# A change to a kernel

A Trainium2 kernel in raw Bass. Each change is traced through the code before it is run; then its result is given, and at the end why.

## The inputs

From the reference program:

~~~python
D_MODEL = 1024
BATCH = 1
SEQ = 256
DEPTH = 1
DEC_BATCH = 8
DEC_SEQ = 1
PAST_LEN = 2048
PAGE_SIZE = 128
A_WIDTH = D_MODEL // 2
A_HEADS = 8
A_HEAD_DIM = A_WIDTH // A_HEADS
B_WIDTH = D_MODEL - A_WIDTH
B_GROUPS = 8
MIX_WIDTH = A_WIDTH + B_WIDTH
IN_WIDTH = 2 * A_WIDTH + 3 * B_WIDTH
CHUNK = 128
CONV_W = 3
N_MEM = 256
X_HEADS = 4
X_HEAD_DIM = D_MODEL // X_HEADS
N_EXPERTS = 32
TOP_K = 4
D_EXPERT = D_MODEL
SWIGLU_LIMIT = 7.0
SWIGLU_ALPHA = 1.702
MOE_BLOCK = 128
EPS = 1e-5
kernel_name = "hybrid_spatialgate_shortconv_memxattn_moe_step"
_drawn_inputs = setup_inputs
def setup_inputs(seed: int = 0) -> dict:
    key = jax.random.key(seed)
    ks = jax.random.split(key, 32)
    f32 = jnp.float32
    nrm = lambda k, shape, s: jax.random.normal(k, shape, f32) * s
    gain = lambda k, shape: 1.0 + 0.05 * jax.random.normal(k, shape, f32)
    return {
        "x_prompt": nrm(ks[0], (BATCH, SEQ, D_MODEL), 1.0),
        "x_sample": nrm(ks[1], (DEC_BATCH, DEC_SEQ, D_MODEL), 1.0),
        "mem_prompt": nrm(ks[2], (BATCH, N_MEM, D_MODEL), 1.0),
        "cache_mem_k": nrm(ks[3], (DEPTH, DEC_BATCH, N_MEM, X_HEADS, X_HEAD_DIM), 1.0),
        "cache_mem_v": nrm(ks[4], (DEPTH, DEC_BATCH, N_MEM, X_HEADS, X_HEAD_DIM), 1.0),
        "state_conv": nrm(ks[5], (DEPTH, DEC_BATCH, CONV_W - 1, B_WIDTH), 1.0),
        "g_mix": gain(ks[6], (DEPTH, D_MODEL)),
        "w_in": nrm(ks[7], (DEPTH, D_MODEL, IN_WIDTH), D_MODEL ** -0.5),
        "g_v": gain(ks[8], (DEPTH, A_HEADS, A_HEAD_DIM)),
        "w_spatial": nrm(ks[9], (DEPTH, A_HEADS, CHUNK, CHUNK), CHUNK ** -0.5),
        "b_spatial": gain(ks[10], (DEPTH, A_HEADS, CHUNK)),
        "w_conv": nrm(ks[11], (DEPTH, CONV_W, B_WIDTH), CONV_W ** -0.5),
        "w_out": nrm(ks[12], (DEPTH, MIX_WIDTH, D_MODEL), MIX_WIDTH ** -0.5),
        "g_xattn": gain(ks[13], (DEPTH, D_MODEL)),
        "g_mem": gain(ks[14], (DEPTH, D_MODEL)),
        "w_q": nrm(ks[15], (DEPTH, D_MODEL, D_MODEL), D_MODEL ** -0.5),
        "w_k": nrm(ks[16], (DEPTH, D_MODEL, D_MODEL), D_MODEL ** -0.5),
        "w_v": nrm(ks[17], (DEPTH, D_MODEL, D_MODEL), D_MODEL ** -0.5),
        "w_xo": nrm(ks[18], (DEPTH, D_MODEL, D_MODEL), D_MODEL ** -0.5),
        "g_moe": gain(ks[19], (DEPTH, D_MODEL)),
        "w_router": nrm(ks[20], (DEPTH, D_MODEL, N_EXPERTS), D_MODEL ** -0.5),
        "b_router": nrm(ks[21], (DEPTH, N_EXPERTS), 0.01),
        "w_gate_up": nrm(ks[22], (DEPTH, N_EXPERTS, D_MODEL, 2 * D_EXPERT), D_MODEL ** -0.5),
        "b_gate_up": nrm(ks[23], (DEPTH, N_EXPERTS, 2 * D_EXPERT), 0.02),
        "w_down": nrm(ks[24], (DEPTH, N_EXPERTS, D_EXPERT, D_MODEL), D_EXPERT ** -0.5),
        "b_down": nrm(ks[25], (DEPTH, N_EXPERTS, D_MODEL), 0.02),
        "g_final": gain(ks[26], (D_MODEL,)),
    }
def setup_inputs(seed=0):
    import zlib
    import numpy as np
    out = dict(_drawn_inputs(seed))
    spreads = {}
    factors = {'g_xattn': 4.064, 'b_gate_up': 6.075, 'b_down': 7.036, 'b_router': 3.082}
    for name, (base, spread) in spreads.items():
        noise = np.random.default_rng([zlib.crc32(name.encode()), seed]).standard_normal(out[name].shape)
        drawn = base * np.exp(spread * noise) if base else spread * noise
        out[name] = __import__('jax').numpy.asarray(drawn.astype(out[name].dtype))
    for name, factor in factors.items():
        out[name] = (out[name] * factor).astype(out[name].dtype)
    return out
~~~

## The kernel

This version passes the check below. Parts that the changes do not touch are left out, as marked.

~~~python
from contextlib import ExitStack
import numpy as np
import concourse.bass as bass
from concourse import mybir
from concourse.alu_op_type import AluOpType as ALU
ACT = mybir.ActivationFunctionType
F32 = mybir.dt.float32
I32 = mybir.dt.int32
AX = mybir.AxisListType
P = 128
D = 1024
KT = D // P
NP_ = 256
NS = 8
T = NP_ + NS
TT = 3
NMEM = 256
HEADS = 4
NE = 32
TOPK = 4
SLOTS = 64
RING = 12
SLOT = 2048
UNITS = 6
RING_UNITS = 8
STEP_AT = [4, 10, 16, 22]
ROWS_GU = 2
ROWS_DN = 4
EPS = 1e-5
LIMIT = 7.0
ALPHA = 1.702
PARAM_WIDTH = [("g_mix", 8), ("g_xattn", 8), ("g_mem", 8), ("g_moe", 8), ("g_final", 8), ("g_v", 4),
               ("w_conv", 12), ("w00", 4), ("state", 64), ("b_sp", 512), ("router", 256), ("b_router", 32),
               ("b_gu", 512)]
PARAM_AT = {}
# ... lines 36 to 39 left out
NPARAM = _at
NGAIN = PARAM_AT["g_v"][0]
IN_CHUNKS = [2, 3, 0, 1, 4, 5, 8, 9, 6, 7]
FRONT_CHUNKS = ([("w_k", c) for c in range(4)] + [("w_v", c) for c in range(4)]
# ... lines 44 to 46 left out
NF = len(FRONT_CHUNKS)
CHUNK_AT = {key: n for n, key in enumerate(FRONT_CHUNKS)}
FIRST_PARTS = [(0, 2), (2, 4), (4, 8)]
GROUPS = ([("k", 0), ("k", 1), ("k", 2), "mem_ssq"] + [("k", m) for m in range(3, 8)]
# ... lines 51 to 55 left out
          + [("out", m) for m in range(8)] + [("q", 0), "ssq1"] + [("q", m) for m in range(1, 8)]
          + [("s", t, h) for t in range(2) for h in range(2)] + ["sS"] + [("pT", h) for h in range(4)]
          + [("o", m) for m in range(4)] + ["pST"] + [("o", m) for m in range(4, 8)] + ["oS", "oST"] + [("xo", m) for m in range(8)]
          + ["lg", "ssq2", "lgT"] + [("htok", n) for n in range(6)] + ["rank", ("ga", 0), "gT", "free", ("ga", 1)])
G = {name: n for n, name in enumerate(GROUPS)}
NG = len(GROUPS)
CONSTS = 10
Y_PARTS = [(0, 2), (2, 4), (4, 6), (6, 7), (7, 8)]
def build(nc, x_t, mem_t, w_k, w_v, w_in, w_out, w_q, w_xo, kc, vc, w_gu, w_dn, params, ws_t,
# ... lines 65 to 67 left out
    with ExitStack() as ctx:
        def sb(name, shape, dt=F32):
            return ctx.enter_context(nc.sbuf_tensor(name, shape, dt))
        def sem(name):
            return ctx.enter_context(nc.semaphore(name))
# ... lines 73 to 77 left out
        before = sb("before", [P, P])
# ... lines 79 to 89 left out
        rank = sb("rank", [P, TT, NE])
# ... lines 91 to 93 left out
        def view(at, *shape):
            n = int(np.prod(shape))
            v = arena[:, at:at + n]
            if len(shape) == 2:
                v = v.rearrange("p (a b) -> p a b", a=shape[0])
            elif len(shape) == 3:
                v = v.rearrange("p (a b c) -> p a b c", a=shape[0], b=shape[1])
            elif len(shape) == 4:
                v = v.rearrange("p (a b c d) -> p a b c d", a=shape[0], b=shape[1], c=shape[2])
            return v
# ... lines 104 to 107 left out
        at = 20 * T
# ... lines 109 to 146 left out
        lg = small[:, 384:480].rearrange("p (a b) -> p a b", a=TT)
# ... lines 148 to 161 left out
        at = 20 * T
        h_tok = [view(at, D), view(at + D, D), h_last]
        unit_at = [sq_at - 4 * SLOT, sq_at - 2 * SLOT]
        assert at + 2 * D <= unit_at[0]
        at = sq_at + 2 * T
        p_hot = view(at, TT, 2 * SLOTS)
# ... lines 168 to 170 left out
        xg = [view(at, KT, 2 * SLOTS), view(h_at, KT, 2 * SLOTS)]
# ... lines 172 to 179 left out
        g_hot = view(sq_at, 2, T)
        assert 2 * T <= KT * T
        ps = ctx.enter_context(nc.psum_tensor("ps", [P, 8, 512], F32))
        def bank(name):
            return ps[:, G[name] % 8, :]
        def par_of(name):
            a, b = PARAM_AT[name]
            return par[:, a:b]
# ... lines 188 to 195 left out
        x_in, gains_in, par_in, ws_in, bdn_in = (
            sem(n) for n in ("x_in", "gains_in", "par_in", "ws_in", "bdn_in"))
        mem_in = [sem(f"mem_in{n}") for n in range(3)]
        landed = [sem(f"landed{n}") for n in range(RING)]
        unit_landed = [sem(f"unit_landed{n}") for n in range(RING_UNITS)]
# ... lines 201 to 206 left out
        grp = sem("grp")
        emptied = sem("emptied")
# ... lines 209 to 247 left out
        p_built = sem("p_built")
        w_built = sem("w_built")
        rank_cut = sem("rank_cut")
        w_used = sem("w_used")
        gu_done = sem("gu_done")
        gu_copied = sem("gu_copied")
        t_done = sem("t_done")
        t_read = sem("t_read")
        g_ready = sem("g_ready")
# ... lines 257 to 263 left out
        side_filled = sem("side_filled")
        side_copied = sem("side_copied")
        c_filled = sem("c_filled")
        c_added = sem("c_added")
        final_ssq = sem("final_ssq")
        y_done = sem("y_done")
        rstd_spread = sem("rstd_spread")
        last_landed = sem("last_landed")
        block = ctx.enter_context(nc.Block())
        def front_free(eng, n):
            kind, c = FRONT_CHUNKS[n]
            if kind == "kc" and c < NS - 1:
                eng.wait_ge(kc_used, c + 1)
            elif kind == "vc" and c < NS - 1:
                eng.wait_ge(vc_used, c + 1)
            else:
                last = {"w_k": ("k", 2 * c + 1), "w_v": ("v", c, 1), "w_in": ("in", 2 * c + 1),
                        "w_out": ("out", 2 * c + 1), "w_q": ("q", 2 * c + 1), "w_xo": ("xo", 2 * c + 1),
                        "kc": "sS", "vc": "oS"}[kind]
                eng.wait_ge(grp, G[last] + 1)
        def unit_buffer(n):
            if n < 2:
                return arena[:, unit_at[n]:unit_at[n] + 2 * SLOT]
            s = (NF + 2 * (n - 2)) % RING
            return ring[:, s:s + 2, :].rearrange("p a n -> p (a n)")
        def columns(t, first):
            pairs = t[:].rearrange("p a (q c) -> p a q c", c=2)
            return pairs[:, :, bass.ds(first, 1), :].rearrange("p a q c -> p a (q c)")
        def hot(t):
            return t[:].rearrange("p a (e s) -> p a e s", e=2)
        @block.sync
        def _(sp):
# ... lines 296 to 307 left out
            def gate_up(expert, number, u):
                n = number % RING_UNITS
                rows = w_gu[bass.ds(expert, 1), 2 * u:2 * u + 2].rearrange("a k p n -> (a k p) n")
                src = rows.rearrange("(p j) n -> p (j n)", j=ROWS_GU)
                sp.dma_start(unit_buffer(n), src).then_inc(unit_landed[n], 16)
            def down_rows(expert, u):
                rows = w_dn[bass.ds(expert, 1), 4 * u:4 * u + 4].rearrange("a k p n -> (a k p) n")
                return rows.rearrange("(p j) n -> p (j n)", j=ROWS_DN)
            def down(expert, number, u):
                n = number % RING_UNITS
                sp.dma_start(unit_buffer(n), down_rows(expert, u)).then_inc(unit_landed[n], 16)
            def first_units(n):
                if n == 0:
                    sp.wait_ge(grp, G["sS"] + 1)
                    sp.wait_ge(mix_stored, 48)
                elif n == 1:
                    sp.wait_ge(grp, G[("o", 7)] + 1)
                    sp.wait_ge(kv_stored, 32)
                else:
                    front_free(sp, NF - RING + 2 * (n - 2))
                    front_free(sp, NF - RING + 2 * (n - 2) + 1)
                gate_up(n // 4, n, n % 4)
            def unit_free(e, n):
                if n == 0:
                    sp.wait_ge(w_used, e * 4 - 1)
                elif n == 1:
                    sp.wait_ge(d_done, e - 1)
                elif n == 5:
                    sp.wait_ge(gu_done, e + 1)
                else:
                    sp.wait_ge(w_used, e * 4 + n - 2)
            def step(e, i, expert, next_expert):
                for n in range(UNITS):
                    unit_free(e, n)
                    if n < 4:
                        gate_up(next_expert, STEP_AT[i] + n, n)
                    else:
                        down(expert, STEP_AT[i] + n, n - 4)
            for n in range(RING_UNITS):
                first_units(n)
            for u in range(2):
                sp.wait_ge(w_used, u + 1)
                down(0, RING_UNITS + u, u)
            sp.wait_ge(w_used, 3)
            gate_up(2, STEP_AT[1], 0)
            sp.wait_ge(gu_done, 1)
            gate_up(2, STEP_AT[1] + 1, 1)
            for n in range(2, UNITS):
# ... lines 356 to 393 left out
        def _(pool):
            counts = {}
            def step(ins, s=pool_step):
                counts[s.name] = counts.get(s.name, 0) + 1
                ins.then_inc(s, 1)
                pool.wait_ge(s, counts[s.name])
# ... lines 400 to 432 left out
            step(nc.gpsimd.memset(g_hot[:, 1, :], 0.0), late_zero)
            pool.wait_ge(grp, G[("xo", 7)] + 1)
            step(nc.gpsimd.memset(y_hot[:, 1, :], 0.0), late_zero)
            def build_w(first, number):
                nc.gpsimd.tensor_tensor(hot(w_hot), hot(p_hot), columns(gate, first).unsqueeze(3).to_broadcast([P, TT, 2, SLOTS]),
                                        ALU.mult).then_inc(w_built, 1)
                pool.wait_ge(w_built, number)
                nc.gpsimd.tensor_tensor(columns(rank, first), columns(rank, first),
                                        sixty4[:].unsqueeze(1).to_broadcast([P, TT, 2]), ALU.subtract).then_inc(rank_cut, 1)
                pool.wait_ge(rank_cut, number)
            pool.wait_ge(gate_ready, 1)
            pool.wait_ge(p_built, 1)
            build_w(0, 1)
            pool.wait_ge(grp, G[("ga", 1)] + 1)
            pool.wait_ge(iters_ready, 2)
            end = pool.value_load(iters[0:1, 0:1], min_val=8, max_val=40)
            with pool.Fori(0, end) as it:
                for part in range(2):
                    pair = it * 2 + part
                    first = (pair + 1) & 15
                    pool.wait_ge(side_filled, pair * 3 + 3)
                    pool.wait_ge(p_built, pair + 2)
                    build_w(first, pair + 2)
        @block.scalar
        def _(act):
# ... lines 458 to 460 left out
            def emptied_by(name):
                act.wait_ge(emptied, G[name] + 1)
            def root(name, v, mean_of=D):
                act.wait_ge(grp, G[name] + 1)
                ins = nc.scalar.activation(v, bank(name)[:, 0:v.shape[-1]], ACT.Sqrt, bias=eps[:], scale=1.0 / mean_of)
                ins.then_inc(std_ready, 1)
            for half in range(2):
                if half == 0:
# ... lines 469 to 538 left out
            act.wait_ge(late_zero, 3)
            act.dma_start(y_hot[0:NE, 1, :], b_down).then_inc(bdn_in, 16)
            act.wait_ge(iters_ready, 2)
            end = act.value_load(iters[0:1, 0:1], min_val=8, max_val=40)
            turns = act.value_load(iters[0:1, 1:2], min_val=7, max_val=39)
            act.wait_ge(emptied, NG)
            def copy_gate_up():
                nc.scalar.activation(gu_sb.rearrange("p (a b) -> p a b", a=2), ps[:, 0:2, :], ACT.Copy).then_inc(gu_copied, 1)
            def copy_gathered(tile, half):
                nc.scalar.activation(xg[tile][:, 4 * half:4 * half + 4, :], ps[:, 5, :].rearrange("p (a b) -> p a b", a=4),
                                     ACT.Copy).then_inc(side_copied, 1)
            def sigmoid():
                nc.scalar.activation(sig[:], tb[:, :, 0:SLOTS], ACT.Sigmoid, scale=ALPHA).then_inc(sig_ready, 1)
            def four_experts(it, final):
                for i in range(4):
                    e, pair = it * 4 + i, it * 2 + i // 2
                    if i % 2 == 0:
                        act.wait_ge(side_filled, pair * 3 + 3)
                        nc.scalar.activation(g_hot[:, i // 2, :], ps[:, 5, 0:T], ACT.Copy).then_inc(side_copied, 1)
                    if not (final and i == 3):
                        act.wait_ge(gu_done, e + 2)
                        act.wait_ge(t_done, e + 1)
                        copy_gate_up()
                    if not (final and i >= 2):
                        act.wait_ge(side_filled, pair * 3 + (5 if i % 2 else 4))
                        copy_gathered((i // 2) % 2 if i % 2 else 1 - i // 2, 1 - i % 2)
                    if not (final and i == 3):
                        act.wait_ge(g_ready, e + 2)
                        sigmoid()
                    act.wait_ge(d_done, e + 1)
                    row = SLOTS * (i % 2)
                    nc.scalar.activation(y_hot[row:row + 64, i // 2, 0:512], ps[0:64, 4, :], ACT.Copy).then_inc(y_left, 1)
            act.wait_ge(gu_done, 1)
            copy_gate_up()
            act.wait_ge(side_filled, 2)
            copy_gathered(1, 0)
            act.wait_ge(g_ready, 1)
            sigmoid()
            with act.Fori(0, turns) as it:
                four_experts(it, False)
            four_experts(turns, True)
            nc.scalar.activation(warm[:], eps[:], ACT.Sqrt)
            for m in range(KT):
                act.wait_ge(c_added, end * 16 + m + 2)
                nc.scalar.activation(h_fm[:, m, :], resid[:, m, :], ACT.Square).then_inc(sq_ready, 1)
            act.wait_ge(final_ssq, 1)
# ... lines 585 to 587 left out
        def _(dve):
            for credit in (t_read, c_added, y_right):
                dve.sem_inc(credit, 1)
            TTN, TS, STT = nc.vector.tensor_tensor, nc.vector.tensor_scalar, nc.vector.scalar_tensor_tensor
            copy = nc.vector.tensor_copy
            steps = [0]
            def link(ins):
                steps[0] += 1
                ins.then_inc(dve_step, 1)
                dve.wait_ge(dve_step, steps[0])
            def filled(name, width=512):
                dve.wait_ge(grp, G[name] + 1)
                return bank(name)[:, 0:width]
            def bc(v, axis, shape):
                return v.unsqueeze(axis).to_broadcast(shape)
            def add_squares(src, m, first_square):
                if m == 0:
                    return
                dve.wait_ge(sq_ready, first_square + m)
                a = src[:, 0, :] if m == 1 else ssum[:, 0:T]
                ins = TTN(ssum[:, 0:T], a, src[:, m, :], ALU.add)
                if m < KT - 1:
                    link(ins)
                else:
                    ins.then_inc(sum_ready, 1)
            def inverse(n, v):
                dve.wait_ge(std_ready, n)
                nc.vector.reciprocal(v, v).then_inc(rstd_ready, 1)
                dve.wait_ge(rstd_ready, n)
            def build_p(pair):
                slots = slot_no[:].unsqueeze(1).unsqueeze(1).to_broadcast([P, TT, 2, SLOTS])
                ranks = columns(rank, pair).unsqueeze(3).to_broadcast([P, TT, 2, SLOTS])
                TTN(hot(p_hot), slots, ranks, ALU.is_equal).then_inc(p_built, 1)
# ... lines 621 to 631 left out
            def mem_key(m):
                TTN(k_fm[:, m, :], filled(("k", m), NMEM), rstd[:, 0, 0:NMEM], ALU.mult).then_inc(emptied, 2 if m == 3 else 1)
# ... lines 634 to 647 left out
            def projected(m, n=1):
                TTN(proj[:, m, :], filled(("in", m), T), rstd[:, n, :], ALU.mult).then_inc(emptied, 1)
# ... lines 650 to 712 left out
            def normalise(n):
                dve.wait_ge(s_exp, n + 1)
                link(nc.vector.reciprocal(att_s[:, 2 * n:2 * n + 2], att_s[:, 2 * n:2 * n + 2]))
                for hh in range(2):
                    v = probs[:, n // 2, 2 * (n % 2) + hh, :]
                    TS(v, v, att_s[:, 2 * n + hh:2 * n + hh + 1], None, ALU.mult).then_inc(
                        emptied if hh else dve_step, 1)
                steps[0] += 1
# ... lines 721 to 802 left out
            nc.vector.tensor_reduce(cmax, b[:, 96:128], AX.X, ALU.max).then_inc(emptied, 7)
            dve.wait_ge(emptied, G["rank"] + 1)
            link(TTN(over, limits[:], cmax.to_broadcast([P, 4]), ALU.is_lt))
            link(nc.vector.tensor_reduce(nover, over, AX.X, ALU.add))
# ... lines 807 to 812 left out
            link(nc.vector.reciprocal(gsum, gsum))
            TTN(gate[:], ex[:], bc(gsum, 2, [P, TT, NE]), ALU.mult).then_inc(gate_ready, 1)
            dve.wait_ge(late_zero, 3)
            for n in range(2):
                copy(xg[0][:, 4 * n:4 * n + 4, :], filled(("ga", n)).rearrange("p (a b) -> p a b", a=4)).then_inc(emptied, 1)
                if n == 0:
                    copy(g_hot[0:NE, 1, :], filled("gT", T)[0:NE]).then_inc(emptied, 2)
            dve.wait_ge(emptied, NG)
            def combine(n, m):
                dve.wait_ge(c_filled, n + 1)
                TTN(resid[:, m, :], resid[:, m, :], ps[:, 6 + m % 2, 0:T], ALU.add).then_inc(c_added, 1)
            dve.wait_ge(iters_ready, 2)
            end = dve.value_load(iters[0:1, 0:1], min_val=8, max_val=40)
            turns = dve.value_load(iters[0:1, 1:2], min_val=7, max_val=39)
            def swiglu(e, expert, buffer):
                dve.wait_ge(t_done, e + 1)
                turned = ps[:, 2:4, :].rearrange("p a (k h s) -> p (a k) h s", h=2, s=SLOTS)
                both = tb.rearrange("p k (h s) -> p k h s", h=2)
                gate_v, up_v = tb[:, :, 0:SLOTS], tb[:, :, SLOTS:2 * SLOTS]
                for h in range(2):
                    bias = b_tiles[:, :, bass.ds(expert, 1), h, :].rearrange("p m a b -> p (a b) m")
                    TTN(both[:, :, h, :].rearrange("p (b m) s -> p b m s", b=2),
                        turned[:, :, h, :].rearrange("p (b m) s -> p b m s", b=2),
                        bc(bias, 3, [P, 2, ROWS_DN, SLOTS]), ALU.add).then_inc(t_read, 1)
                    dve.wait_ge(t_read, e * 2 + 2 + h)
                    if h == 0:
                        TS(gate_v, gate_v, LIMIT, None, ALU.min).then_inc(g_ready, 1)
                    else:
                        TS(up_v, up_v, LIMIT, -LIMIT, ALU.min, ALU.max).then_inc(u_ready, 1)
                dve.wait_ge(u_ready, e + 1)
                dve.wait_ge(g_ready, e + 1)
                STT(up_v, up_v, 1.0, gate_v, ALU.add, ALU.mult).then_inc(ug_ready, 1)
                dve.wait_ge(sig_ready, e + 1)
                dve.wait_ge(ug_ready, e + 1)
                TTN(hid[buffer][:], up_v, sig[:], ALU.mult).then_inc(hid_ready, 1)
            def four_experts(it, final):
                for i in range(4):
                    e, pair = it * 4 + i, it * 2 + i // 2
                    if i % 2 and not (final and i == 3):
                        dve.wait_ge(side_filled, pair * 3 + 4)
                        dve.wait_ge(rank_cut, pair + 2)
                        build_p((pair + 2) & 15)
                    dve.wait_ge(c_added, e * 4 + 1)
                    for r in range(4):
                        combine(e * 4 + r, 4 * (i % 2) + r)
                    if not (final and i == 3):
                        swiglu(e + 1, (it & 7) * 4 + i + 1 if i < 3 else ((it + 1) & 7) * 4, (i + 1) % 2)
                    dve.wait_ge(d_done, e + 1)
                    row = SLOTS * (i % 2)
                    copy(y_hot[row:row + 64, i // 2, 512:1024], ps[64:128, 4, :]).then_inc(y_right, 1)
            dve.wait_ge(rank_cut, 1)
            build_p(1)
            swiglu(0, 0, 0)
            with dve.Fori(0, turns) as it:
                four_experts(it, False)
            four_experts(turns, True)
            dve.wait_ge(c_added, end * 16 + 1)
            for m in range(KT):
                dve.wait_ge(c_filled, end * 16 + m + 1)
                TTN(resid[:, m, :], resid[:, m, :], ps[:, (0, 1, 2, 3, 5, 6, 7, 4)[m], 0:T], ALU.add).then_inc(c_added, 1)
            inverse(5, rstd[:, 0, 0:T // 4])
            dve.wait_ge(c_added, end * 16 + 8 + 1)
            dve.wait_ge(rstd_spread, 1)
            for m in range(KT):
# ... lines 877 to 880 left out
        def _(pe):
# ... lines 882 to 884 left out
            def keep_busy(b, n):
                for _ in range(n):
                    mm(b[:, 0:P], ones[:], ones[:], start=True, stop=True)
            def begin(name):
                if G[name] >= 8:
                    before_it = GROUPS[G[name] - 8]
                    if before_it[0] == "htok":
                        pe.wait_ge(tok_copied, before_it[1] + 1)
                    else:
                        pe.wait_ge(emptied, G[name] - 7)
                return bank(name)
            def chunk(key):
                n = CHUNK_AT[key]
                pe.wait_ge(landed[n % RING], 16 * (n // RING + 1))
                return ring[:, n % RING, :]
            def sum_squares(name, n, width, token_tiles=0):
                b = begin(name)
                pe.wait_ge(sum_ready, n)
                if width:
                    last = mm(b[:, 0:width], ones[:], ssum[:, 0:width], start=True, stop=True)
                for t in range(token_tiles):
                    last = mm(b[:, width + t:width + t + 1], ssum[:, P * t:P * t + P], ones[:, 0:1], start=True, stop=True)
                last.then_inc(grp, 1)
            def project(kind, m, source, c=None, ready=None):
                w = chunk((kind, m // 2)).rearrange("p (k n) -> p k n", k=KT)
                b = begin((kind if c is None else c, m))
                src = source(0)
                width = src.shape[-1]
                for k in range(KT):
                    if ready is not None:
                        pe.wait_ge(ready[0], ready[1] + k + 1)
                    last = mm(b[:, 0:width], w[:, k, P * (m % 2):P * (m % 2) + P], source(k),
                              start=(k == 0), stop=(k == KT - 1))
                last.then_inc(grp, 1)
# ... lines 919 to 945 left out
            def gained(k):
                return h_fm[:, k, :]
# ... lines 948 to 975 left out
            def mixed(k):
                return proj[:, k if k < 4 else 8 + k, :]
# ... lines 978 to 1071 left out
                last = mm(b[:, NE * (s + 1):128].rearrange("p (a e) -> p a e", e=NE), ones[:], later,
                          start=False, stop=(s == TT - 1))
            last.then_inc(grp, 1)
            def gather(b, n, begun=False):
                for part in range(4):
                    first = 512 * n + 256 * (part // ROWS_GU) + part % ROWS_GU
                    for t in range(TT):
                        if begun:
                            pe.wait_ge(p_built if t == 2 else first_p, 1 if t == 2 else t + 1)
                        last = mm(b[:, P * part:P * part + P], h_tok[t][:, first:first + ROWS_GU * (P - 1) + 1:ROWS_GU], p_hot[:, t, :],
                                  start=(t == 0), stop=(t == TT - 1))
                return last
            pe.wait_ge(late_zero, 3)
            pe.wait_ge(tok_copied, 6)
            b = begin(("ga", 0))
            keep_busy(b, 2)
            gather(b, 0, begun=True).then_inc(grp, 1)
            pe.wait_ge(iters_ready, 2)
            end = pe.value_load(iters[0:1, 0:1], min_val=8, max_val=40)
            turns = pe.value_load(iters[0:1, 1:2], min_val=7, max_val=39)
            b = begin("gT")
            pe.wait_ge(gate_ready, 1)
            for t in range(TT):
                last = turn(b[0:NE, P * t:P * t + P], gate[:, t, :], ident[:])
            last.then_inc(grp, 2)
            gather(begin(("ga", 1)), 1).then_inc(grp, 1)
            pe.wait_ge(bdn_in, 16)
            pe.wait_ge(emptied, NG - 1)
            def combine(n, r, m, pair):
                if r == 0:
                    pe.wait_ge(c_added, n + 1)
                elif r >= 2:
                    pe.wait_ge(c_added, n + r - 1 + 1)
                mm(ps[:, 6 + m % 2, 0:T], y_hot[:, pair, P * m:P * m + P], g_hot[:, pair, :],
                   start=True, stop=True).then_inc(c_filled, 1)
            def gate_up_unit(w, u, tile, half):
                for k in (2 * u, 2 * u + 1):
                    for n in range(2):
                        for h in range(2):
                            at = SLOT * (k % 2) + D * h + 512 * n
                            last = mm(ps[64 * h:64 * h + 64, n, :], tile[:, k, SLOTS * half:SLOTS * half + SLOTS],
                                      w[:, at:at + 512], start=(k == 0), stop=(k == KT - 1))
                last.then_inc(w_used if u < 3 else gu_done, 1)
            def turn_gate_up(e):
                pe.wait_ge(gu_copied, e + 1)
                pe.wait_ge(t_read, e * 2 + 1)
                for f in range(KT):
                    first = P * ROWS_DN * (f // ROWS_DN) + f % ROWS_DN
                    last = turn(ps[:, 2 + f // 4, P * (f % 4):P * (f % 4) + P],
                                gu_sb[:, first:first + ROWS_DN * (P - 1) + 1:ROWS_DN], ident[:])
                last.then_inc(t_done, 1)
            for u in range(4):
                if u == 2:
                    pe.wait_ge(emptied, NG)
                pe.wait_ge(unit_landed[u], 16)
                gate_up_unit(unit_buffer(u), u, xg[0], 0)
            pe.wait_ge(p_built, 2)
            gather(ps[:, 5, :], 0).then_inc(side_filled, 1)
            turn_gate_up(0)
            def four_experts(it, final):
                for i in range(4):
                    e, twin = it * 4 + i, it * 2 + i // 2
                    def unit(n):
                        number = STEP_AT[i] + n
                        pe.wait_ge(unit_landed[number % RING_UNITS], it * 48 + 16 * (number // RING_UNITS + 1))
                        return unit_buffer(number % RING_UNITS)
                    if i % 2 == 0:
                        pe.wait_ge(side_copied, twin * 3 + 2)
                        pe.wait_ge(w_built, twin + 1)
                        for t in range(TT):
                            width = P if t < 2 else NS
                            last = turn(ps[:, 5, P * t:P * t + width], w_hot[0:width, t, :],
                                        ident[0:width, 0:width])
                        last.then_inc(side_filled, 1)
                    pair = 1 - i // 2
                    def combine_two(r):
                        if i % 2 == 0 and r == 0:
                            pe.wait_ge(y_left, e + 1)
                            pe.wait_ge(y_right, e + 1)
                        for n in (r, r + 1):
                            combine(e * 4, n, 4 * (i % 2) + n, pair)
                    if final and i == 3:
                        combine_two(0)
                        combine_two(2)
                    else:
                        if i % 2:
                            pe.wait_ge(side_copied, twin * 3 + 4)
                        for u in range(4):
                            gate_up_unit(unit(u), u, xg[((i + 1) // 2) % 2], (i + 1) % 2)
                            if u == 0:
                                combine_two(0)
                            elif u == 2:
                                combine_two(2)
                        if not (final and i == 2):
                            pe.wait_ge(side_copied, twin * 3 + (4 if i % 2 else 3))
                            pe.wait_ge(p_built, twin + (3 if i % 2 else 2))
                            gather(ps[:, 5, :], 1 - i % 2).then_inc(side_filled, 1)
                        turn_gate_up(e + 1)
                    pe.wait_ge(hid_ready, e + 1)
                    pe.wait_ge(y_left, e + 1)
                    pe.wait_ge(y_right, e + 1)
                    for u in range(2):
                        w = unit(u if final and i == 3 else 4 + u)
                        for k in range(4 * u, 4 * u + 4):
                            if final and i == 3 and k == 6:
                                pe.wait_ge(last_landed, 16)
                            for h in range(2):
                                at = D * (k % 4) + 512 * h
                                last = mm(ps[64 * h:64 * h + 64, 4, :], hid[i % 2][:, k, :], w[:, at:at + 512],
                                          start=(k == 0), stop=(k == KT - 1))
                        last.then_inc(d_done if u else w_used, 1)
            with pe.Fori(0, turns) as it:
                four_experts(it, False)
            four_experts(turns, True)
            pe.wait_ge(y_left, end * 4 + 1)
            pe.wait_ge(y_right, end * 4 + 1)
            pe.wait_ge(c_added, end * 16 + 1)
            pe.wait_ge(side_copied, turns * 6 + 6)
            for m in range(KT):
                mm(ps[:, (0, 1, 2, 3, 5, 6, 7, 4)[m], 0:T], y_hot[:, 1, P * m:P * m + P], g_hot[:, 1, :],
                   start=True, stop=True).then_inc(c_filled, 1)
            width = T // 4
            for m in range(KT):
# ... lines 1195 to 1204 left out
def feature_major(a):
    return np.ascontiguousarray(a.reshape(a.shape[0], -1, P).transpose(2, 1, 0))
def weight_chunks(w):
    k, n = w.shape[0] // P, w.shape[1] // 256
    return np.ascontiguousarray(w.reshape(k, P, n, 256).transpose(2, 1, 0, 3)).reshape(n, P, k * 256)
def kernel(**inputs):
# ... lines 1211 to 1242 left out
    for name, v in arrays.items():
        given[f"in_{name}"] = np.ascontiguousarray(v)
        args.append(nc.dram_tensor(f"in_{name}", v.shape, F32, kind="ExternalInput").ap())
    for name, shape in outs.items():
        args.append(nc.dram_tensor(f"out_{name}", shape, F32, kind="ExternalOutput").ap())
# ... lines 1248 to 1259 left out
~~~

## The check

Each version is built for the chip and then run in the instruction-level simulator with its race detector on. The run must end, and the outputs must be finite and agree with the reference within bounds. A version can fail by a data race, a semaphore race, a deadlock, NaN or inf, wrong values, a read of memory that it has not written, or a refusal by the build. The simulator fills memory that was never written with NaN and refuses most reads of bytes that still belong to an earlier tile.

## Change 1, to the kernel above

~~~diff
--- before.py
+++ after.py
@@ -56,7 +56,7 @@
           + [("out", m) for m in range(8)] + [("q", 0), "ssq1"] + [("q", m) for m in range(1, 8)]
           + [("s", t, h) for t in range(2) for h in range(2)] + ["sS"] + [("pT", h) for h in range(4)]
           + [("o", m) for m in range(4)] + ["pST"] + [("o", m) for m in range(4, 8)] + ["oS", "oST"] + [("xo", m) for m in range(8)]
-          + ["lg", "ssq2", "lgT"] + [("htok", n) for n in range(6)] + ["rank", ("ga", 0), "gT", "free", ("ga", 1)])
+          + ["lg", "ssq2", "lgT"] + [("htok", n) for n in range(6)] + ["rank", ("ga", 0), "free0", "free1", "gT"] + [("ga", n) for n in range(1, 4)])
 G = {name: n for n, name in enumerate(GROUPS)}
 NG = len(GROUPS)
 CONSTS = 10
@@ -268,6 +268,10 @@
         final_ssq = sem("final_ssq")
         y_done = sem("y_done")
         rstd_spread = sem("rstd_spread")
+        ga_filled = sem("ga_filled")
+        ga_copied = sem("ga_copied")
+        half_used = sem("half_used")
+        half_landed = sem("half_landed")
         last_landed = sem("last_landed")
         block = ctx.enter_context(nc.Block())
         def front_free(eng, n):
@@ -345,9 +349,12 @@
                         down(expert, STEP_AT[i] + n, n - 4)
             for n in range(RING_UNITS):
                 first_units(n)
-            for u in range(2):
-                sp.wait_ge(w_used, u + 1)
-                down(0, RING_UNITS + u, u)
+            sp.wait_ge(half_used, 1)
+            sp.dma_start(unit_buffer(0)[:, 0:SLOT], down_rows(0, 0)[:, 0:SLOT]).then_inc(half_landed, 16)
+            sp.wait_ge(w_used, 1)
+            sp.dma_start(unit_buffer(0)[:, SLOT:2 * SLOT], down_rows(0, 0)[:, SLOT:2 * SLOT]).then_inc(unit_landed[0], 16)
+            sp.wait_ge(w_used, 2)
+            down(0, RING_UNITS + 1, 1)
             sp.wait_ge(w_used, 3)
             gate_up(2, STEP_AT[1], 0)
             sp.wait_ge(gu_done, 1)
@@ -443,14 +450,14 @@
             pool.wait_ge(gate_ready, 1)
             pool.wait_ge(p_built, 1)
             build_w(0, 1)
-            pool.wait_ge(grp, G[("ga", 1)] + 1)
+            pool.wait_ge(ga_filled, 4)
             pool.wait_ge(iters_ready, 2)
             end = pool.value_load(iters[0:1, 0:1], min_val=8, max_val=40)
             with pool.Fori(0, end) as it:
                 for part in range(2):
                     pair = it * 2 + part
                     first = (pair + 1) & 15
-                    pool.wait_ge(side_filled, pair * 3 + 3)
+                    pool.wait_ge(side_filled, pair * 3 + 1 + 1)
                     pool.wait_ge(p_built, pair + 2)
                     build_w(first, pair + 2)
         @block.scalar
@@ -547,33 +554,39 @@
             def copy_gathered(tile, half):
                 nc.scalar.activation(xg[tile][:, 4 * half:4 * half + 4, :], ps[:, 5, :].rearrange("p (a b) -> p a b", a=4),
                                      ACT.Copy).then_inc(side_copied, 1)
-            def sigmoid():
+            def sigmoid(e):
+                act.wait_ge(g_ready, e + 1)
                 nc.scalar.activation(sig[:], tb[:, :, 0:SLOTS], ACT.Sigmoid, scale=ALPHA).then_inc(sig_ready, 1)
             def four_experts(it, final):
                 for i in range(4):
-                    e, pair = it * 4 + i, it * 2 + i // 2
+                    e, pair, nxt = it * 4 + i, it * 2 + i // 2, 1 - i // 2
+                    pos = pair * 3 + 2 * (i % 2)
                     if i % 2 == 0:
-                        act.wait_ge(side_filled, pair * 3 + 3)
+                        act.wait_ge(side_filled, pos + 2)
                         nc.scalar.activation(g_hot[:, i // 2, :], ps[:, 5, 0:T], ACT.Copy).then_inc(side_copied, 1)
+                        pos = pos + 1
                     if not (final and i == 3):
+                        sigmoid(e)
+                    if not (final and i >= 2):
+                        if i % 2:
+                            act.wait_ge(side_filled, pos + 2)
+                            copy_gathered(nxt, 1)
                         act.wait_ge(gu_done, e + 2)
                         act.wait_ge(t_done, e + 1)
                         copy_gate_up()
-                    if not (final and i >= 2):
-                        act.wait_ge(side_filled, pair * 3 + (5 if i % 2 else 4))
-                        copy_gathered((i // 2) % 2 if i % 2 else 1 - i // 2, 1 - i % 2)
-                    if not (final and i == 3):
-                        act.wait_ge(g_ready, e + 2)
-                        sigmoid()
+                        if i % 2 == 0:
+                            act.wait_ge(side_filled, pos + 2)
+                            copy_gathered(nxt, 0)
+                    if final and i == 2:
+                        act.wait_ge(gu_done, e + 2)
+                        act.wait_ge(t_done, e + 1)
+                        copy_gate_up()
+                        sigmoid(e + 1)
                     act.wait_ge(d_done, e + 1)
                     row = SLOTS * (i % 2)
                     nc.scalar.activation(y_hot[row:row + 64, i // 2, 0:512], ps[0:64, 4, :], ACT.Copy).then_inc(y_left, 1)
             act.wait_ge(gu_done, 1)
             copy_gate_up()
-            act.wait_ge(side_filled, 2)
-            copy_gathered(1, 0)
-            act.wait_ge(g_ready, 1)
-            sigmoid()
             with act.Fori(0, turns) as it:
                 four_experts(it, False)
             four_experts(turns, True)
@@ -813,10 +826,12 @@
             link(nc.vector.reciprocal(gsum, gsum))
             TTN(gate[:], ex[:], bc(gsum, 2, [P, TT, NE]), ALU.mult).then_inc(gate_ready, 1)
             dve.wait_ge(late_zero, 3)
-            for n in range(2):
-                copy(xg[0][:, 4 * n:4 * n + 4, :], filled(("ga", n)).rearrange("p (a b) -> p a b", a=4)).then_inc(emptied, 1)
-                if n == 0:
-                    copy(g_hot[0:NE, 1, :], filled("gT", T)[0:NE]).then_inc(emptied, 2)
+            for n in range(4):
+                dve.wait_ge(ga_filled, n + 1)
+                ins = copy(xg[0][:, 2 * n:2 * n + 2, :], bank(("ga", n))[:, 0:256].rearrange("p (a b) -> p a b", a=2))
+                ins.then_inc(ga_copied if n < 3 else emptied, 1 if n < 3 else 3)
+                if n == 1:
+                    copy(g_hot[0:NE, 1, :], filled("gT", T)[0:NE]).then_inc(emptied, 4)
             dve.wait_ge(emptied, NG)
             def combine(n, m):
                 dve.wait_ge(c_filled, n + 1)
@@ -845,24 +860,26 @@
                 dve.wait_ge(sig_ready, e + 1)
                 dve.wait_ge(ug_ready, e + 1)
                 TTN(hid[buffer][:], up_v, sig[:], ALU.mult).then_inc(hid_ready, 1)
+            def combine_four(e, i):
+                dve.wait_ge(c_added, e * 4 + 1)
+                for r in range(4):
+                    combine(e * 4 + r, 4 * (i % 2) + r)
             def four_experts(it, final):
                 for i in range(4):
-                    e, pair = it * 4 + i, it * 2 + i // 2
-                    if i % 2 and not (final and i == 3):
-                        dve.wait_ge(side_filled, pair * 3 + 4)
-                        dve.wait_ge(rank_cut, pair + 2)
-                        build_p((pair + 2) & 15)
-                    dve.wait_ge(c_added, e * 4 + 1)
-                    for r in range(4):
-                        combine(e * 4 + r, 4 * (i % 2) + r)
+                    e, pair, expert0 = it * 4 + i, it * 2 + i // 2, (it & 7) * 4
+                    if i % 2 == 0:
+                        dve.wait_ge(side_filled, pair * 3 + 1)
+                        dve.wait_ge(rank_cut, pair + 1)
+                        build_p((pair + 1) & 15)
                     if not (final and i == 3):
-                        swiglu(e + 1, (it & 7) * 4 + i + 1 if i < 3 else ((it + 1) & 7) * 4, (i + 1) % 2)
+                        swiglu(e, expert0 + i, i % 2)
+                        combine_four(e, i)
+                    if final and i == 2:
+                        combine_four(e + 1, i + 1)
+                        swiglu(e + 1, expert0 + i + 1, 1)
                     dve.wait_ge(d_done, e + 1)
                     row = SLOTS * (i % 2)
                     copy(y_hot[row:row + 64, i // 2, 512:1024], ps[64:128, 4, :]).then_inc(y_right, 1)
-            dve.wait_ge(rank_cut, 1)
-            build_p(1)
-            swiglu(0, 0, 0)
             with dve.Fori(0, turns) as it:
                 four_experts(it, False)
             four_experts(turns, True)
@@ -1072,20 +1089,21 @@
                 last = mm(b[:, NE * (s + 1):128].rearrange("p (a e) -> p a e", e=NE), ones[:], later,
                           start=False, stop=(s == TT - 1))
             last.then_inc(grp, 1)
-            def gather(b, n, begun=False):
-                for part in range(4):
+            def gather(b, n, parts=range(4), begun=False):
+                for at, part in enumerate(parts):
                     first = 512 * n + 256 * (part // ROWS_GU) + part % ROWS_GU
                     for t in range(TT):
-                        if begun:
+                        if begun and part == 0:
                             pe.wait_ge(p_built if t == 2 else first_p, 1 if t == 2 else t + 1)
-                        last = mm(b[:, P * part:P * part + P], h_tok[t][:, first:first + ROWS_GU * (P - 1) + 1:ROWS_GU], p_hot[:, t, :],
+                        last = mm(b[:, P * at:P * at + P], h_tok[t][:, first:first + ROWS_GU * (P - 1) + 1:ROWS_GU], p_hot[:, t, :],
                                   start=(t == 0), stop=(t == TT - 1))
                 return last
             pe.wait_ge(late_zero, 3)
             pe.wait_ge(tok_copied, 6)
             b = begin(("ga", 0))
             keep_busy(b, 2)
-            gather(b, 0, begun=True).then_inc(grp, 1)
+            gather(b, 0, range(2), begun=True).then_inc(ga_filled, 1)
+            gather(begin(("ga", 1)), 0, range(2, 4)).then_inc(ga_filled, 1)
             pe.wait_ge(iters_ready, 2)
             end = pe.value_load(iters[0:1, 0:1], min_val=8, max_val=40)
             turns = pe.value_load(iters[0:1, 1:2], min_val=7, max_val=39)
@@ -1093,10 +1111,7 @@
             pe.wait_ge(gate_ready, 1)
             for t in range(TT):
                 last = turn(b[0:NE, P * t:P * t + P], gate[:, t, :], ident[:])
-            last.then_inc(grp, 2)
-            gather(begin(("ga", 1)), 1).then_inc(grp, 1)
-            pe.wait_ge(bdn_in, 16)
-            pe.wait_ge(emptied, NG - 1)
+            last.then_inc(grp, 4)
             def combine(n, r, m, pair):
                 if r == 0:
                     pe.wait_ge(c_added, n + 1)
@@ -1111,7 +1126,7 @@
                             at = SLOT * (k % 2) + D * h + 512 * n
                             last = mm(ps[64 * h:64 * h + 64, n, :], tile[:, k, SLOTS * half:SLOTS * half + SLOTS],
                                       w[:, at:at + 512], start=(k == 0), stop=(k == KT - 1))
-                last.then_inc(w_used if u < 3 else gu_done, 1)
+                    yield last
             def turn_gate_up(e):
                 pe.wait_ge(gu_copied, e + 1)
                 pe.wait_ge(t_read, e * 2 + 1)
@@ -1121,13 +1136,18 @@
                                 gu_sb[:, first:first + ROWS_DN * (P - 1) + 1:ROWS_DN], ident[:])
                 last.then_inc(t_done, 1)
             for u in range(4):
-                if u == 2:
+                if u >= 2:
+                    gather(begin(("ga", u)), 1, range(2 * u - 4, 2 * u - 2)).then_inc(ga_filled, 1)
+                if u == 3:
                     pe.wait_ge(emptied, NG)
+                if u < 3:
+                    pe.wait_ge(ga_copied, u + 1)
                 pe.wait_ge(unit_landed[u], 16)
-                gate_up_unit(unit_buffer(u), u, xg[0], 0)
-            pe.wait_ge(p_built, 2)
-            gather(ps[:, 5, :], 0).then_inc(side_filled, 1)
-            turn_gate_up(0)
+                first, second = gate_up_unit(unit_buffer(u), u, xg[0], 0)
+                if u == 0:
+                    first.then_inc(half_used, 1)
+                second.then_inc(w_used if u < 3 else gu_done, 1)
+            pe.wait_ge(bdn_in, 16)
             def four_experts(it, final):
                 for i in range(4):
                     e, twin = it * 4 + i, it * 2 + i // 2
@@ -1135,41 +1155,51 @@
                         number = STEP_AT[i] + n
                         pe.wait_ge(unit_landed[number % RING_UNITS], it * 48 + 16 * (number // RING_UNITS + 1))
                         return unit_buffer(number % RING_UNITS)
+                    pos = twin * 3 + 2 * (i % 2)
                     if i % 2 == 0:
-                        pe.wait_ge(side_copied, twin * 3 + 2)
+                        pe.wait_ge(side_copied, pos + 1)
                         pe.wait_ge(w_built, twin + 1)
                         for t in range(TT):
                             width = P if t < 2 else NS
                             last = turn(ps[:, 5, P * t:P * t + width], w_hot[0:width, t, :],
                                         ident[0:width, 0:width])
                         last.then_inc(side_filled, 1)
-                    pair = 1 - i // 2
-                    def combine_two(r):
+                        pos = pos + 1
+                    def gather_half():
+                        pe.wait_ge(side_copied, pos + 1)
+                        pe.wait_ge(p_built, twin + 2)
+                        gather(ps[:, 5, :], i % 2).then_inc(side_filled, 1)
+                    def combine_two(e, i, r):
                         if i % 2 == 0 and r == 0:
                             pe.wait_ge(y_left, e + 1)
                             pe.wait_ge(y_right, e + 1)
                         for n in (r, r + 1):
-                            combine(e * 4, n, 4 * (i % 2) + n, pair)
-                    if final and i == 3:
-                        combine_two(0)
-                        combine_two(2)
-                    else:
-                        if i % 2:
-                            pe.wait_ge(side_copied, twin * 3 + 4)
+                            combine(e * 4, n, 4 * (i % 2) + n, 1 - i // 2)
+                    if not (final and i == 3):
                         for u in range(4):
-                            gate_up_unit(unit(u), u, xg[((i + 1) // 2) % 2], (i + 1) % 2)
+                            if u == 2 and i % 2:
+                                pe.wait_ge(side_copied, twin * 3 + 4)
+                            *_, last = gate_up_unit(unit(u), u, xg[((i + 1) // 2) % 2], (i + 1) % 2)
+                            last.then_inc(w_used if u < 3 else gu_done, 1)
                             if u == 0:
-                                combine_two(0)
+                                turn_gate_up(e)
+                                if i % 2:
+                                    gather_half()
+                            elif u == 1:
+                                combine_two(e, i, 0)
                             elif u == 2:
-                                combine_two(2)
-                        if not (final and i == 2):
-                            pe.wait_ge(side_copied, twin * 3 + (4 if i % 2 else 3))
-                            pe.wait_ge(p_built, twin + (3 if i % 2 else 2))
-                            gather(ps[:, 5, :], 1 - i % 2).then_inc(side_filled, 1)
+                                combine_two(e, i, 2)
+                        if i % 2 == 0 and not (final and i == 2):
+                            gather_half()
+                    if final and i == 2:
+                        for r in (0, 2):
+                            combine_two(e + 1, i + 1, r)
                         turn_gate_up(e + 1)
                     pe.wait_ge(hid_ready, e + 1)
                     pe.wait_ge(y_left, e + 1)
                     pe.wait_ge(y_right, e + 1)
+                    if i == 0:
+                        pe.wait_ge(half_landed, 16)
                     for u in range(2):
                         w = unit(u if final and i == 3 else 4 + u)
                         for k in range(4 * u, 4 * u + 4):
@@ -1186,7 +1216,7 @@
             pe.wait_ge(y_left, end * 4 + 1)
             pe.wait_ge(y_right, end * 4 + 1)
             pe.wait_ge(c_added, end * 16 + 1)
-            pe.wait_ge(side_copied, turns * 6 + 6)
+            pe.wait_ge(side_copied, turns * 6 + 5)
             for m in range(KT):
                 mm(ps[:, (0, 1, 2, 3, 5, 6, 7, 4)[m], 0:T], y_hot[:, 1, P * m:P * m + P], g_hot[:, 1, :],
                    start=True, stop=True).then_inc(c_filled, 1)
~~~

### Trace

1. The diff, hunk by hunk.
   - GROUPS: `free0`, `free1` are inserted, and there are four `ga` groups. This alters PSUM banks and `NG`.
   - Semaphores: `ga_filled`, `ga_copied`, `half_used`, `half_landed` are new.
   - SP: the first `down` unit is split into two column halves of `unit_buffer(0)`.
   - Pool: the `ga_filled` wait is new, and the `side_filled` threshold becomes `pair * 3 + 1 + 1`.
   - ACT: `sigmoid(e)` is moved, `copy_gathered` and `copy_gate_up` are reordered, and the prologue loses its gather copy and sigmoid.
   - DVE: the `ga` copies go in quarters into `xg[0]`; `build_p` and `swiglu` move into the loop body.
   - PE: `gather` takes parts, `gate_up_unit` becomes a generator, and `turn_gate_up(e)` runs after unit 0 of the next expert. The gathers and combines move, and so does the last `side_copied` count.

2. Groups. Let R = `G["rank"]`. Then ga0 = R+1, free0 = R+2, free1 = R+3, gT = R+4, ga1..3 = R+5..R+7, and NG = R+8. `emptied` stands at R+1 after rank. gT adds 4 and the last `ga` copy adds 3, which gives R+8 = NG. `begin` for gT and ga1..3 finds predecessors htok 2..5, covered by `pe.wait_ge(tok_copied, 6)`. R mod 8 depends on left-out lines. The old order, which waited for `NG - 1` before writing banks 0 and 1, fits R mod 8 = 6, so the free groups would be banks 0 and 1. No fault shows here.

3. Quarter gathers. `gather(b, 0, range(2))` fills 256 columns, and the DVE copies `bank(...)[:, 0:256]` to `xg[0][:, 2n:2n+2, :]`. Unit u reads k = 2u, 2u+1 after `ga_copied` u+1, and unit 3 reads after `emptied` NG. These agree.

4. Split down load. The first yield of unit 0 covers k = 0, which uses `w[:, 0:SLOT]`. SP overwrites that half after `half_used` 1, and the other half after `w_used` 1. The PE's `half_landed` wait at i = 0 precedes the down products. The two halves have separate semaphores, so this is sound.

5. Does Pool hang on its last `side_filled` wait? The passing code's ACT waits for `side_filled` 2 after only one printed gather, and the old PE end wait is `turns * 6 + 6`. Both imply one unprinted initial credit on `side_filled` and on `side_copied`. With that credit, the turn of pair p brings `side_filled` to 3p+2. The last pair, 2·end−1, reaches 3(2·end−1)+2, exactly Pool's `pair * 3 + 1 + 1`. New copies total 1 + 6·turns + 4 = 6·turns + 5, the new final wait. No hang.

6. p_hot. DVE `build_p(pair + 1)` waits for `side_filled` 3p+1, the second gather of pair p (for p = 0 the credit, with `emptied` NG ordering the prologue gathers). It also waits for `rank_cut` p+1, after Pool's `build_w` of pair p. `gather_half` waits for `p_built` twin+2. Sound.

7. Banks 0 and 1. In the prologue PE unit 3 finishes with `gu_done` 1. ACT then runs `act.wait_ge(gu_done, 1)` and `copy_gate_up()`, an activation reading `ps[:, 0:2, :]`, then `gu_copied` becomes 1. On PE the next instructions are `pe.wait_ge(bdn_in, 16)`, and at i = 0 `side_copied` ≥ 1 (the credit), `w_built` ≥ 1, three turns into bank 5, and then `gate_up_unit(unit(0), 0, xg[0], 1)`. That last one writes `ps[64 * h:64 * h + 64, n, :]` for n = 0, 1 with `start=(k == 0)`.

8. Does anything hold that unit until the copy is done? The only wait on the copy is `pe.wait_ge(gu_copied, e + 1)` inside `turn_gate_up`. It is now called under `if u == 0:` after the unit has been issued. `unit(0)` waits for `unit_landed[4]`, number 4, which SP loads through `first_units(4)`; `front_free` there waits on earlier PE work. `bdn_in` is a DMA issued by ACT before `copy_gate_up`. `w_built` 1 comes from Pool after `gate_ready` and `p_built` only. No wait reaches ACT's copy.

9. The old order had `turn_gate_up(0)` before the loop and `turn_gate_up(e + 1)` at the end of every turn, so PE had passed `gu_copied` before it wrote banks 0 and 1 again. The move removes that edge. The Trainium skill's PSUM page says a TensorE write and a ScalarE read of the same bank and quadrant at once is a collision, not arbitrated by hardware. The overview page states that engines synchronize only through semaphores. The reader covers all 128 partitions of both banks, so every quadrant overlaps.

10. A middle trip, i = 1, e = 1. ACT's copy that makes `gu_copied` 2 follows `gu_done` 2 and `t_done` 1. PE leaves i = 0 after `hid_ready` 1, `y_left` 1 and `y_right` 1. `hid_ready` 1 follows `sigmoid(0)`, which ACT issues before that copy; `y_left` 1 is a start credit, since ACT's own increment follows `d_done`. Unit 0 again writes banks 0 and 1 unordered with the copy.

11. `xg[1]` has a like fault. At i = 0 ACT issues `copy_gathered(1, 0)` after `side_filled` 3, making `side_copied` 3. PE at i = 1 reads `xg[1][:, 0:2, 0:64]` in unit 0, while its wait for `side_copied` 3 sits in `gather_half` after that unit. The `u == 2` wait comes later still. The waits listed in step 10 do not reach that copy either, so this is a second unordered pair, in SBUF.

12. Other places. `copy_gate_up` overwrites `gu_sb` only after `t_done` e+1, so the turns are safe. Bank 2-3 turns wait for `t_read` 2e+1, which the credit and both bias adds supply. The final i = 2 branch combines and turns in the order ACT and DVE expect: DVE combines four before `swiglu(e + 1)`, and PE combines before `turn_gate_up(e + 1)`.

13. Weighing. No certain deadlock was found, because the counts agree once the unprinted credits are inferred. The earliest fault is PE's unit 0 of the first loop turn writing banks 0 and 1 while ACT's copy of expert 0's gate and up sums has no ordering with it. It exists on every schedule and recurs each turn, with the `xg[1]` race after it. Wrong values could follow, but the race detector should report the unordered access first. The forecast is a data race.

Verdict before the run: it fails with a data race (chance of passing: 5 in 100).

### Result

The version failed with a data race.

~~~text
PsumBankConflict: PSUM bank conflict (core 0): Activation READ(ps) and the earlier PE WRITE(ps) both use PSUM bank 0, partitions 0-31, and nothing orders them: the earlier instruction is PE instruction #815 and engine Activation is only synchronized with PE instructions through #807.
Prior Instruction I-3504 :  PE Matmult out=[dt.float32@ps_set:[[4096, 64], [1, 512]]] in=[dt.float32@ring_set+6144:[[24576, 128], [1, 512]], dt.float32@arena_set+17144:[[22200, 128], [1, 64]]] start_tensor_calc=False stop_tensor_calc=False tile_size=(128, 64) tile_position=(0, 0) 
Current Instruction I-1085 : ACT Activation wait:S[gu_done]>=1 out=[dt.float32@arena_set+19560:[[22200, 128], [1, 1024]]] in=[dt.float32@ps_set:[[4096, 128], [1, 1024]], 0, 1, 0] func=ActivationFunctionType.Copy  update:S[gu_copied]++1
~~~

## Trying a fix

Steps 7 and 8 found this fault: Activation I-1085 is the prologue `copy_gate_up()` waiting `gu_done` >= 1, and PE #815 (I-3504) is the loop's first write into bank 0, past #807. Unit 0 needs `gu_copied` first; step 11's `xg[1]` pair needs `side_copied` there too.

~~~diff
--- before.py
+++ after.py
@@ -1177,4 +1177,7 @@
                             combine(e * 4, n, 4 * (i % 2) + n, 1 - i // 2)
                     if not (final and i == 3):
+                        pe.wait_ge(gu_copied, e + 1)
+                        if i % 2:
+                            pe.wait_ge(side_copied, twin * 3 + 3)
                         for u in range(4):
                             if u == 2 and i % 2:
~~~

Both waits now stand before unit 0, so banks 0 and 1 are copied out before they are rewritten, and `xg[1]` or `xg[0]` columns 0 to 3 are filled before odd trips read them. ACT reaches both copies on work PE issued in the trip before, ahead of its `d_done` wait, so no cycle appears. The credits on `side_filled`, `side_copied` and `y_left` are inferred; a fault in left-out lines could still show. Chance of passing: 86 in 100.

The patched version passed the check.

The pass confirms that the two added waits leave no race or deadlock in the simulator; the patched version was not run on a chip. It cures the fault. Unit 0 no longer overlaps ACT's copy out of banks 0 and 1, an overlap that was never safe. The `side_copied` wait was not tested alone, so the run does not prove that the `xg` pair needed it. The starting credits were inferred, since their lines are left out. One remark of the try is wrong: PE #815 is not the loop's first write into bank 0. Its `start_tensor_calc=False` marks a matmul with k above 0, and unit 0 writes bank 0 with k = 0 before it. Three turns and the four matmuls of k = 0 follow #807, so #815 fits the first matmul of k = 1 in the same unit 0, and the fault is the same.

## Why change 1 failed

The rule is on the Trainium skill's PSUM and overview pages: engines run independently, and semaphores alone order one after another. In the passing kernel `turn_gate_up(0)` before the loop, and `turn_gate_up(e + 1)` after the gate-up units, passed the `gu_copied` wait before banks 0 and 1 were rewritten. On odd trips a wait for `side_copied` at `twin * 3 + 4` stood before all four units. On a chip a TensorE write beside a ScalarE read of one bank and quadrant raises `PSUM_COLLISION`, and the sums may be overwritten uncopied (not run).

The trace in hindsight. Steps 7 to 9 decided it, and hold on the deciding point. Step 9's "at the end of every turn" is loose: in the passing kernel the down products follow `turn_gate_up(e + 1)`, and the last trip does not call it.

Step 11's second race is not in the message, and no run showed it. The code bears it out: the copy in question raises `side_copied` to 3 if the starting credit is 1, and nothing before unit 0 at i = 1 waited for that count. The patched version adds that wait.

Steps 2, 5 and 10 inferred bank numbers and starting credits that rest on left-out lines. The pass of the patched version supports the credits of step 5, since the `side_filled` thresholds and the final `side_copied` wait are unchanged.

To carry over. When a consumer step that carries the wait on another engine's PSUM copy is moved behind the next matmuls into the same banks, check that a wait that reaches that copy, directly or through another engine's waits, still stands before their first write, and do the same for SBUF tiles they read.
